# A change to a kernel

A Trainium2 kernel in raw Bass. Each change is traced through the code before it is run; then its result is given, and at the end why.

## The inputs

From the reference program:

~~~python
D_MODEL = 1024
BATCH = 1
SEQ = 256
DEPTH = 2
HEAD_DIM = 64
N_RET_HEADS = 6
N_ATTN_HEADS = 6
N_GMLP_GROUPS = 4
GMLP_GROUP_DIM = 64
RET_WIDTH = N_RET_HEADS * HEAD_DIM
ATTN_WIDTH = N_ATTN_HEADS * HEAD_DIM
GMLP_WIDTH = N_GMLP_GROUPS * GMLP_GROUP_DIM
MIX_WIDTH = RET_WIDTH + ATTN_WIDTH + GMLP_WIDTH
IN_PROJ_WIDTH = 4 * RET_WIDTH + 3 * ATTN_WIDTH + 2 * GMLP_WIDTH
RET_CHUNK = 128
GMLP_CHUNK = 128
DILATED_PATTERNS = ((128, 1), (512, 4), (2048, 16))
ROPE_THETA = 10000.0
FFN_HIDDEN = ((8 * D_MODEL + 3 * 256 - 1) // (3 * 256)) * 256
EPS = 1e-6
DEPTH_2 = 1
GRID_W = 64
CTX_LEN = 256
SSD_EXPAND = 2
D_INNER = SSD_EXPAND * D_MODEL
SSD_HEADDIM = 64
SSD_HEADS = D_INNER // SSD_HEADDIM
SSD_GROUPS = 4
SSD_STATE = 128
SSD_CONV = 5
SSD_CHUNK = 128
D_BC = SSD_GROUPS * SSD_STATE
D_XBC = D_INNER + 2 * D_BC
POOL_WINDOWS = (2, 4, 8, 16)
POOL_WIDTH = D_MODEL
POOL_GROUPS = len(POOL_WINDOWS)
POOL_GROUP_DIM = POOL_WIDTH // POOL_GROUPS
MOE_GROUPS = 4
def setup_inputs(seed=0):
    out = dict(first_inputs(seed))
    for name, value in second_inputs(seed + 1).items():
        if name != "x":
            out[name + "_2"] = value
    return out
def setup_inputs(seed=0):
    import zlib
    import numpy as np
    out = dict(_drawn_inputs(seed))
    spreads = {}
    factors = {'ctx_2': 8.0,
     'c_ctx_2': 8.0,
     'b_gate_2': 6.802,
     'conv_b_2': 57.187,
     'd_skip_2': 64.0,
     'ssd_norm_g_2': 5.235,
     'ln2_b_2': 2.971,
     'b_router_group_2': 20.561,
     'b_router_expert_2': 8.0}
    for name, (base, spread) in spreads.items():
        noise = np.random.default_rng([zlib.crc32(name.encode()), seed]).standard_normal(out[name].shape)
        drawn = base * np.exp(spread * noise) if base else spread * noise
        out[name] = __import__('jax').numpy.asarray(drawn.astype(out[name].dtype))
    for name, factor in factors.items():
        out[name] = (out[name] * factor).astype(out[name].dtype)
    return out
~~~

## The kernel

This version passes the check below. Parts that the changes do not touch are left out, as marked.

~~~python
import itertools
import numpy as np
from contextlib import ExitStack
import concourse.bass as bass
from concourse import mybir
F32 = mybir.dt.float32
F32R = mybir.dt.float32r
I32 = mybir.dt.int32
ALU = mybir.AluOpType
ACT = mybir.ActivationFunctionType
AXX = mybir.AxisListType.X
P = 128
D = 1024
# ... lines 14 to 24 left out
CST = [("ident", 128), ("ones", 128), ("tle", 128), ("tge", 128), ("tlt", 128), ("tgt", 128),
# ... lines 26 to 33 left out
def constants():
    p = np.arange(128)[:, None]
    f = np.arange(128)[None, :]
    c = {
        "ident": p == f, "ones": np.ones((128, 128)), "tle": p <= f, "tge": p >= f, "tlt": p < f, "tgt": p > f,
# ... lines 39 to 64 left out
    for k in (2, 4, 8, 16):
        m = np.ones((256, 256))
        cnt = np.ones(256)
# ... lines 68 to 75 left out
class Queue:
# ... lines 77 to 85 left out
    def wait(self, *tokens):
        for t in tokens:
            if t is None:
                continue
            if self.seen.get(id(t[0]), 0) < t[1]:
                self.seen[id(t[0])] = t[1]
                self.ops.append(("w", t[0], t[1]))
# ... lines 93 to 103 left out
    def last(self):
        return (self.sem, self.n) if self.n else None
# ... lines 106 to 120 left out
def program(nc, A, out, stage=99):
    st = ExitStack()
    with st:
        sb = lambda name, shape, dt=F32: st.enter_context(nc.sbuf_tensor(name, shape, dt))
# ... lines 125 to 130 left out
        X = sb("X", [P, 2, D])
# ... lines 132 to 140 left out
        AR = 26624
        ar_at = nc.sbuf_base + (-nc.sbuf_base) % 32
        ar = sb("arena", [P, AR])
# ... lines 144 to 148 left out
        ps = st.enter_context(nc.psum_tensor("ps", [P, 8, 512], F32))
        def C(name):
            return cst[:, co[name][0]:co[name][0] + co[name][1]]
        def view(at, *dims, rounded=False):
# ... lines 153 to 156 left out
            v = (ar_r if rounded else ar)[:, at:at + n]
# ... lines 158 to 162 left out
        ident, ones = C("ident"), C("ones")
        T = Queue("pe", sem("s_pe"))
        V = Queue("dve", sem("s_dve"))
        S = Queue("act", sem("s_act"))
        G = Queue("pool", sem("s_pool"))
# ... lines 168 to 177 left out
        class Stream:
            def __init__(self, slots, tag):
# ... lines 180 to 182 left out
                self.free = [None] * len(slots)
# ... lines 184 to 187 left out
            def send(self):
# ... lines 189 to 193 left out
                Y.wait(*(self.free[k] or ()))
# ... lines 195 to 208 left out
            def done(self, *tokens):
                self.free[self.finished % len(self.slots)] = tokens
# ... lines 211 to 214 left out
        class Split:
# ... lines 216 to 244 left out
            def split(self):
# ... lines 246 to 250 left out
                t1 = S.run(lambda e: e.activation(hi, src, ACT.Copy), self.sent[u], self.done_q.get(n - 4))
# ... lines 252 to 255 left out
                self.freed.setdefault(("part", u), []).extend([t1, t2])
                if n + 1 == len(self.quarters) or self.quarters[n + 1][0] != u:
                    self.freed[u] = self.freed[("part", u)]
# ... lines 259 to 325 left out
        def expert_stream(tag, free):
            base = [None, 1, None, 0, 2, 3, None, None]
            arena = iter([ar[:, at:at + SLOT] for at in (14336, 18432, 22528, 10240)])
            slots = [next(arena) if k is None else ring[:, k * SLOT:(k + 1) * SLOT] for k in base]
            w2 = Stream(slots, tag)
            w2.free = list(free)
# ... lines 332 to 340 left out
        class Banks:
            def __init__(self):
                self.at = 0
                self.free = [()] * 8
            def get(self):
                while self.free[self.at % 8] is None:
                    self.at += 1
                b = self.at % 8
                self.at += 1
                T.wait(*self.free[b])
                self.free[b] = None
                return b, ps[:, b, :]
            def read(self, b, *tokens):
                self.free[b] = tokens
        B = Banks()
        def mm(o, l, r, start, stop):
            T.put(lambda e: e.matmul(o, l, r, start=start, stop=stop))
        def mm_end(o, l, r, start, stop):
            return T.run(lambda e: e.matmul(o, l, r, start=start, stop=stop))
        def mm_sum(o, pairs):
            n = len(pairs)
            for i, (l, r) in enumerate(pairs[:-1]):
                mm(o, l, r, i == 0, False)
            return mm_end(o, pairs[-1][0], pairs[-1][1], n == 1, True)
        def mm3(o, l, r, start, stop):
            (lh, ll), (rh, rl) = l, r
            mm(o, lh, rh, start, False)
            mm(o, lh, rl, False, False)
            return mm_end(o, ll, rh, False, stop)
        def tr(o, i, idn=None):
            idn = ident if idn is None else idn
            return T.run(lambda e: e.transpose(o, i, idn))
        turn = [0]
        def copy(o, i, *after):
            turn[0] += 1
            if turn[0] % 2:
                return S.run(lambda e: e.activation(o, i, ACT.Copy), *after)
            return V.run(lambda e: e.tensor_copy(o, i), *after)
        def act(o, i, f, *after, **kw):
            return S.run(lambda e: e.activation(o, i, f, **kw), *after)
        def tt(q, o, a, b, op, *after):
            return q.chain(lambda e: e.tensor_tensor(o, a, b, op), *after)
        def ts(q, o, a, s1, s2, op0, op1=None, *after):
            if op1 is None:
                return q.chain(lambda e: e.tensor_scalar(o, a, s1, None, op0), *after)
            return q.chain(lambda e: e.tensor_scalar(o, a, s1, s2, op0, op1), *after)
        def stt(o, a, s, b, op0, op1, *after):
            return V.chain(lambda e: e.scalar_tensor_tensor(out=o, in0=a, scalar=s, in1=b, op0=op0, op1=op1), *after)
        def red(o, i, op, *after):
            return V.chain(lambda e: e.tensor_reduce(o, i, AXX, op), *after)
# ... lines 391 to 393 left out
        def rsqrt(o, i, scale, eps, n, *after):
            t1 = ts(V, o, i, scale, eps, ALU.mult, ALU.add, *after)
# ... lines 396 to 399 left out
        t_x = dma(S, X[:, :, :], A["x"][0].rearrange("(t p) d -> p t d", p=P))
# ... lines 401 to 425 left out
        b, bk = B.get()
        T.wait(t_cst, t_col0)
        tt_ = tr(bk[:, 0:P], colrow[:, 0, :])
# ... lines 429 to 441 left out
        def ada_units(u0, u1):
            pend = None
            for u in range(u0, u1):
                for h in range(2):
                    tw = ada_sent[2 * u + h]
                    for k in range(4 * h, 4 * h + 4):
                        for which in range(2 if u < 4 else 1):
# ... lines 449 to 452 left out
                            else:
                                t1 = stt(a, i, s_, a, ALU.mult, ALU.add, tw)
# ... lines 455 to 465 left out
        def ada_sums(u, t1):
            b, bk = B.get()
            T.wait(t1)
            if u // 2 in (2, 5):
                t2 = mm_end(bk, ones, AD[u % 2][:, 0, :], True, True)
# ... lines 471 to 473 left out
            else:
                n = 2 if u < 4 else 1
                for which in range(n):
                    for c in range(4):
                        t2 = mm_end(bk[:, 4 * which + c:4 * which + c + 1], AD[u % 2][:, which, c * P:(c + 1) * P], ones[:, 0:1], True, True)
                for which in range(n):
                    o = modc[:, 4 * u:4 * u + 4, which]
                    t3 = tt(V, o, bk[:, 4 * which:4 * which + 4], colT[:, 2, 4 * u:4 * u + 4], ALU.add, t2)
                    if u // 2 in (1, 4):
                        t3 = ts(V, o, o, 1.0, None, ALU.add)
# ... lines 484 to 490 left out
        def rope_tables():
            b, bk = B.get()
            T.wait(t_col1)
            for i in range(1, 3):
                t1 = tr(bk[:, i * P:(i + 1) * P], colrow[:, i, :])
            B.read(b, V.run(lambda e, i=bk[:, P:384].rearrange("p (a b) -> p a b", a=2): e.tensor_copy(colT[:, 1:3, :], i), t1))
            V.chain(lambda e: e.tensor_copy(posf[:, :], posi[:, :]), t_pos)
            for t in range(2):
                ts(V, rt[:, 0, t, :], C("invf"), posf[:, t:t + 1], None, ALU.mult, None, t_cst)
            MAGIC = 12582912.0
            ts(V, rt[:, 1, :, :], rt[:, 0, :, :], 1.0 / (2 * PI), MAGIC, ALU.mult, ALU.add)
            ts(V, rt[:, 1, :, :], rt[:, 1, :, :], MAGIC, None, ALU.subtract)
            for c in (C1, C2, C3):
                stt(rt[:, 0, :, :], rt[:, 1, :, :], -c, rt[:, 0, :, :], ALU.mult, ALU.add)
            ts(V, rt[:, 0, :, :], rt[:, 0, :, :], 3.1415925, -3.1415925, ALU.min, ALU.max)
            stt(rt[:, 1, :, :], rt[:, 0, :, :], -1.0, rt[:, 0, :, :], ALU.mult, ALU.max)
            t1 = ts(V, rt[:, 1, :, :], rt[:, 1, :, :], -1.0, PI / 2, ALU.mult, ALU.add)
# ... lines 508 to 513 left out
        XS = view(18304, 2, D)
        YT = view(0, 8, 256)
        Z = view(4096, 2, 3200)
        QKT = view(10496, 12, 256)
        YY = view(13568, 2, D)
        c1 = ar[:, 15616:15616 + cn1]
# ... lines 520 to 538 left out
        def transposed_tile(dst, src, t, c, *after, ncols=8, base=0):
            toks = []
            for q in range(ncols // 4):
                b, bk = B.get()
                T.wait(*after)
                for j in range(4):
                    k = 4 * q + j
                    tk = tr(bk[:, j * P:(j + 1) * P], src[:, t, k * P:(k + 1) * P])
                te = c(dst[:, 4 * q:4 * q + 4, base + t * P:base + (t + 1) * P], bk.rearrange("p (a b) -> p a b", a=4), q, tk)
# ... lines 548 to 550 left out
        def transposed(dst, src, c, n, dst_free, *after, base=0):
            toks = []
            for t in range(2):
                toks += transposed_tile(dst, src, t, lambda o, i, q, tk: c(o, i, q, tk, *dst_free), *after, ncols=n, base=base)
            return toks
        junk = [None, None]
        def inv_rms(t, at, halves, *after):
            for h, (i, tk) in enumerate(halves):
                junk[h] = t1 = act(JUNK[:, h, :], i, ACT.Square, tk, junk[h], *after, scale=1.0 / 32, accum_out=stat[:, at + h:at + h + 1])
            t1 = stt(stat[:, at + 2:at + 3], stat[:, at:at + 1], 1e-6, stat[:, at + 1:at + 2], ALU.add, ALU.add, t1)
            t1 = G.chain(lambda e: e.tensor_tensor(stat[:, at + 3:at + 4], stat[:, at + 2:at + 3], negh[:, 0:1], ALU.pow), t1, t_neg)
            return stat[:, at + 3:at + 4], t1
        def rms_scale(t, tx, *after):
            sl = lambda h: X[:, t, h * 512:(h + 1) * 512]
            r, t1 = inv_rms(t, 200 + 8 * t, [(sl(h), tx[h]) for h in range(2)])
            return ts(V, XS[:, t, :], X[:, t, :], r, None, ALU.mult, None, t1, *after)
        def rms_turn(t, g, t_xs, *after):
            toks = []
            for q in range(2):
                b, bk = B.get()
                T.wait(t_xs)
                for j in range(4):
                    tk = tr(bk[:, j * P:(j + 1) * P], XS[:, t, (4 * q + j) * P:(4 * q + j + 1) * P])
                part = lambda v: v[:, 4 * q:4 * q + 4, t * P:(t + 1) * P]
                t1 = V.run(lambda e, o=part(HTR), i=bk.rearrange("p (a b) -> p a b", a=4), s=bc(gcol(g + 4 * q, 4), P):
                           e.tensor_tensor(o, i, s, ALU.mult), tk, *after)
                B.read(b, t1)
                t2 = act(part(HTH), part(HTR), ACT.Copy, t1, *after)
                t3 = V.run(lambda e, o=part(HTL), i=part(HTR), h=part(HTH): e.tensor_tensor(o, i, h, ALU.subtract), t2, *after)
# ... lines 580 to 582 left out
        def add_normed(t, halves, slot, t_g):
            r, t1 = inv_rms(t, 216 + 8 * t, [(bk, tk) for b, bk, tk in halves])
            out = []
            for h, (b, bk, tk) in enumerate(halves):
# ... lines 587 to 594 left out
        def group_norm(v, tmp, a, bdim, st0, res, *after):
# ... lines 596 to 599 left out
            red(s0, v, ALU.add, *after)
            yield
            t1 = ts(V, s0, s0, 1.0 / 64, None, ALU.mult)
# ... lines 603 to 607 left out
            t1 = red(s1, tmp, ALU.add, t1)
            yield
            t1 = ts(V, f1, f1, 1.0 / 64, 1e-6, ALU.mult, ALU.add, t1)
# ... lines 611 to 634 left out
        def turn_heads(c0, k0, toks):
            out = []
            for t in range(2):
                for n0, n in ((0, 4), (4, 2)):
                    b, bk = B.get()
                    T.wait(toks[t])
                    for j in range(n):
                        c = c0 + (n0 + j) * P
                        tk = tr(bk[:, j * P:(j + 1) * P], Z[:, t, c:c + P])
                    te = copy(QKT[:, k0 + n0:k0 + n0 + n, t * P:(t + 1) * P], bk[:, 0:n * P].rearrange("p (a b) -> p a b", a=n), tk)
# ... lines 645 to 647 left out
        def modulated(o, i, q, tk, sc_, which, *f):
            s_ = modc[:, 8 * (sc_ + 1) + 4 * q:8 * (sc_ + 1) + 4 * q + 4, which]
            h_ = modc[:, 8 * sc_ + 4 * q:8 * sc_ + 4 * q + 4, which]
            tt(V, o, i, bc(s_, P), ALU.mult, tk, *f)
            return tt(V, o, o, bc(h_, P), ALU.add)
# ... lines 653 to 657 left out
        def turn_in(src, t, which, base, *after):
            toks = []
            for q in range(2):
                b, bk = B.get()
                T.wait(*after)
                for j in range(4):
                    tk = tr(bk[:, j * P:(j + 1) * P], src[:, t, (4 * q + j) * P:(4 * q + j + 1) * P])
                part = lambda v, q=q: v[:, 4 * q:4 * q + 4, base + t * P:base + (t + 1) * P]
                if q:
                    for j in range(4):
                        f = 4 + j
                        t1 = act(HH[:, f, base + t * P:base + (t + 1) * P], bk[:, j * P:(j + 1) * P], ACT.Identity, tk,
                                 scale=modc[:, 8 + f:9 + f, which], bias=modc[:, f:f + 1, which])
                else:
                    t1 = modulated(part(HH), bk.rearrange("p (a b) -> p a b", a=4), q, tk, 0, which)
                B.read(b, t1)
                t2 = act(part(HHH), part(HH), ACT.Copy, t1)
                toks.append((part, t1, t2))
            out = []
            for part, t1, t2 in toks:
                t3 = V.run(lambda e, o=part(HHL), i=part(HH), h=part(HHH): e.tensor_tensor(o, i, h, ALU.subtract), t2)
# ... lines 679 to 682 left out
        def layer(l, t_xs, t_arena, late):
# ... lines 684 to 688 left out
            def z_store(u, t, b, bk, te):
                c0, n = Z_UNITS[u]
                o = Z[:, t, c0:c0 + n]
                if u == 4:
                    act(o[:, 0:128], bk[:, 0:128], ACT.Copy, te, *t_arena)
                    tc = act(o[:, 128:512], bk[:, 128:512], ACT.Silu, te)
                elif u == 5:
                    act(o[:, 0:128], bk[:, 0:128], ACT.Copy, te, *t_arena)
# ... lines 697 to 721 left out
            for t in range(2):
# ... lines 723 to 726 left out
                for k in range(8):
                    w = raws[k // 4][1].rearrange("p (a b) -> p a b", a=4)
                    te = (mm if k < 7 else mm_end)(bk, HTR[:, k, t * P:(t + 1) * P], w[:, k % 4, :], k == 0, k == 7)
# ... lines 730 to 734 left out
            t_in = [T.last(), V.last(), S.last()]
# ... lines 736 to 747 left out
            for g in range(4):
                te = tr(bk[:, g * P:(g + 1) * P], WS[:, g, :])
            t_wst = tt(V, WST[:, :, :], bk.rearrange("p (a b) -> p a b", a=4),
                       C("tle").unsqueeze(1).to_broadcast([P, 4, P]), ALU.mult, te, T.last())
            B.read(b, t_wst)
            def scores(k0, q0, h, toks, causal_rows):
# ... lines 754 to 757 left out
                if causal_rows:
                    mm(bk[:, 0:128], Q[:, 0:128], K[:, 0:128], True, True)
                    te = mm_end(bk[:, 128:384], Q[:, 128:256], K[:, 0:256], True, True)
                else:
                    mm(bk[:, 0:256], K[:, 0:128], Q[:, 0:256], True, True)
                    te = mm_end(bk[:, 256:384], K[:, 128:256], Q[:, 128:256], True, True)
                return b, bk, te
            def weighted(bo, s_, c0, h):
                v0 = lambda t: Z[:, t, c0 + h * 64:c0 + h * 64 + 64]
                o = slice(h * 64, h * 64 + 64)
                mm(bo[0][1][:, o], s_[:, 0:128], v0(0), True, True)
                mm(bo[1][1][:, o], s_[:, 128:256], v0(0), True, False)
                return mm_end(bo[1][1][:, o], s_[:, 256:384], v0(1), False, True)
# ... lines 771 to 787 left out
            def att_scores(h):
# ... lines 789 to 795 left out
                t2 = ts(V, nm[:, h, :], mx[:, h, :], -0.125, None, ALU.mult)
# ... lines 797 to 800 left out
            def att_turn(h):
                b, bk = B.get()
                T.wait(att[h])
                for j in range(3):
                    t4 = tr(bk[:, j * P:(j + 1) * P], PP[:, h % 2, j * P:(j + 1) * P])
                used_p[h % 2] = t4
                att[h] = act(PT[:, h % 2, :], bk[:, 0:384], ACT.Copy, t4, used_t[h % 2])
# ... lines 808 to 825 left out
            for t, (b, bk) in enumerate(bor):
                t3 = act(YY[:, t, 0:384], bk[:, 0:384], ACT.Copy, used_s[1], *t_arena)
# ... lines 828 to 848 left out
            for t in range(2):
                for g in range(4):
                    te = mm_end(bk[:, g * P + t * 64:g * P + t * 64 + 64], WST[:, g, :],
# ... lines 852 to 859 left out
            dump(f"d_y{l}", YY[:, :, :], V.last())
            turn_y = lambda t: transposed_tile(YT, YY, t, lambda o, i, q, tk: copy(o, i, tk, *zt), ty)
# ... lines 862 to 885 left out
            zt = [T.last()]
# ... lines 887 to 889 left out
            part = lambda v, k, t: v[:, k, t * P:(t + 1) * P]
            def project(t, hooks):
                T.wait(*t_y[t])
                for k in range(8):
                    u, w = raws[k // 2]
                    for h in range(2):
                        c = (k % 2) * D + h * 512
                        te = mm_end(banks[t, h][1], part(YT, k, t), w[:, c:c + 512], k == 0, k == 7)
# ... lines 898 to 904 left out
            t_xs = [None, None]
            t_h = [None, None]
            def turn_h(t, te):
                t_h[t] = rms_turn(t, 16 + 8 * l, t_xs[t], te)
            te0 = project(0, {3: [turn_y1]})
            t_xh = add_normed(0, [banks[0, h] + (te0,) for h in range(2)], 0, t_gm)
            t_xs[0] = rms_scale(0, t_xh, *zt)
# ... lines 912 to 914 left out
            t_xs[1] = rms_scale(1, t_xh)
            row_used[0] = V.last()
# ... lines 917 to 919 left out
            free_g = [V.last(), G.last(), S.last()]
            def gate_up_raw(bk, w, c0, c1):
                for i in range(2):
                    x = w[:, i * 1024:(i + 1) * 1024].rearrange("p (a b) -> p a b", a=8)
                    te = mm_sum(bk[:, 256 * i + c0:256 * i + c1], [(x[:, k, :], HTR[:, k, c0:c1]) for k in range(8)])
                return te
            def activated(b, bk, te, c):
# ... lines 927 to 932 left out
                t3 = act(ACH[:, c, :], r, ACT.Copy, t2)
# ... lines 934 to 943 left out
            for h in range(2):
                ada_load(2 * u0 + h, T.last(), *free_g)
# ... lines 946 to 963 left out
            t_xs = [None, None]
            first, x0 = [], [None]
            def lhs_ac(k, t):
                T.wait(*t_ac[k])
                if k == 6:
                    drain(ada)
                    if l == 1 and not t_ctx:
                        t_ctx.append(dma(G, CX, A["ctx_2"][0].rearrange("(t p) d -> p t d", p=P), T.last(), V.last()))
# ... lines 972 to 978 left out
                return part(ACH, k, t), part(ACL, k, t)
            def first_down(te0):
                t_x0 = x0[0] = add_normed(0, [banks[0, h] + (te0,) for h in range(2)], 1, t_gf)
                if l == 0:
                    t_xs[0] = rms_scale(0, t_x0)
                    return lambda: first.extend(rms_turn(0, 8, t_xs[0], T.last()))
                last = len(K1.units)
                assert last % 4 == 2
                K2.freed.update({-2: K1.freed[last - 2], -1: K1.freed[last - 1]})
# ... lines 988 to 995 left out
            row_used[1] = V.last()
            if l == 0:
                t_xs[1] = rms_scale(1, t_x1)
                te1 = te
                def late(t):
                    return first if t == 0 else rms_turn(1, 8, t_xs[1], te1)
                return late, t_xs, [te, V.last(), G.last(), S.last()]
            return x0[0], t_x1, te
        xs0 = [rms_scale(t, [t_x, t_x]) for t in range(2)]
# ... lines 1005 to 1016 left out
        t_wr0 = dma(G, wr[:, :, 0:4], A["w_router_group_2"][0].rearrange("(k p) n -> p k n", p=P))
        s_wr = sem("s_wr")
        for g in range(4):
            t_wr1 = dma(G, wr[:, :, 4 + 8 * g:12 + 8 * g], A["w_router_expert_2"][0, g].rearrange("(k p) n -> p k n", p=P), s=s_wr)
        t_wr1 = (s_wr, 64)
        t_arena = []
        late, t_xs, t_arena = layer(0, xs0, t_arena, lambda t: rms_turn(t, 0, xs0[t]))
        t_x0, t_x1, te = layer(1, t_xs, t_arena, late)
        dump("d_xb1", X[:, :, :], *t_x1)
        outs = []
        def finish():
            if not outs:
                outs.append(dma(Y, out[0].rearrange("(t p) d -> p t d", p=P), X[:, :, :], V.last(), G.last()))
# ... lines 1030 to 1047 left out
        XST = view(8192, 16, 256)
# ... lines 1049 to 1056 left out
        ACST = ar[0:64, 20224:20480]
# ... lines 1058 to 1060 left out
        TCS = [view(22544, 2, 256)[:, 0, :], view(22544, 2, 256)[:, 1, :], GB[:, 0, 0:256]]
        DTT = ar[0:64, 23056:23568]
# ... lines 1063 to 1073 left out
        K2.both = False
# ... lines 1075 to 1089 left out
        V.wait(T.last(), S.last(), G.last())
# ... lines 1091 to 1096 left out
        t_tok, t_bt, t_ct, t_xs = [], [], [], []
        pend = []
        def to_tokens(c, i, tca, tcl):
            b, bk = B.get()
            T.wait(tca, tcl)
            for t in range(2):
                tk = tr(bk[:, t * P:(t + 1) * P], TCS[c % 3][:, t * P:(t + 1) * P])
            tc_used[c % 3] = tk
            n = 2
            if c < 16:
                n = 4
                for t in range(2):
                    tk = tr(bk[:, (2 + t) * P:(3 + t) * P], XST[:, c, t * P:(t + 1) * P])
            dst = XC[:, :, c * P:(c + 1) * P] if c < 16 else BCT[:, :, (c - 16) * P:(c - 15) * P]
            k1 = copy(dst, bk[:, 0:256].rearrange("p (a b) -> p a b", a=2), tk)
            t_tok.append(k1)
            k2 = None
            if c < 16:
                turn[0] += 1
                k2 = copy(XL[:, :, c * P:(c + 1) * P], bk[:, 256:512].rearrange("p (a b) -> p a b", a=2), tk)
# ... lines 1117 to 1119 left out
        def dt_project():
            b, bk, te = sequence_chunk(0)
            t1 = act(DTT, bk[0:64, :], ACT.Copy, te)
            B.read(b, t1)
            aux["dtt"] = t1
        def dt_softplus():
# ... lines 1126 to 1128 left out
            for i in range(4):
                te = tr(bk[:, i * 64:(i + 1) * 64], DTT[:, i * P:(i + 1) * P], ident[0:64, 0:64])
# ... lines 1131 to 1135 left out
            t2 = stt(sp0, dtf, -1.0, dtf, ALU.mult, ALU.min)
# ... lines 1137 to 1139 left out
            ts(V, sp0, sp1, 2.0, None, ALU.add, None, t3)
# ... lines 1141 to 1147 left out
            ts(V, sp3, sp2, 1.0 / 13, None, ALU.mult)
            for n in (11, 9, 7, 5, 3):
                yield
                stt(sp3, sp3, 1.0 / n, sp2, ALU.add, ALU.mult)
            yield
            stt(sp3, sp3, 1.0, sp1, ALU.add, ALU.mult)
            ts(V, sp0, dtf, 0.0, None, ALU.max)
            yield
            stt(dtf, sp3, 2.0, sp0, ALU.mult, ALU.add)
            ts(V, small[:, R_ALOG:R_ALOG + 64], small[:, R_ALOG:R_ALOG + 64], -1.0, None, ALU.mult, None, t_na)
# ... lines 1158 to 1160 left out
        def dt_sums():
# ... lines 1162 to 1165 left out
            for tile, d, terms in (
                    (0, f_, [("tgt", 0), ("ones", 1)]), (0, r_, [("tlt", 0)]),
                    (1, f_, [("tgt", 1)]), (1, r_, [("tlt", 1), ("ones", 0)]),
                    (2, f_, [("tle", 2)]), (2, r_, [("tge", 2), ("ones", 3)]),
                    (3, f_, [("tle", 3), ("ones", 2)]), (3, r_, [("tge", 3)])):
                te = mm_sum(bk[:, tile * 64 + d.start:tile * 64 + d.stop], [(C(n), AA[:, a, d]) for n, a in terms])
# ... lines 1172 to 1176 left out
        def dt_turn():
# ... lines 1178 to 1180 left out
            for t in range(2):
                te = tr(bk[0:64, t * P:(t + 1) * P], ACS[:, t, :])
# ... lines 1183 to 1196 left out
        def state_sum(g):
            made_w = list(xw_used)
            t_h0[g] = []
            for d in range(2):
                b, bk = B.get()
                T.wait(made_w[d])
                te = mm_sum(bk, [(BCT[:, t, g * P:(g + 1) * P], XW[:, d, t, :]) for t in range(2)])
# ... lines 1204 to 1212 left out
        def blocks(d):
            if d == 0:
                return [(0, 0, 256, C("nf"), 0), (1, 128, 256, C("nf")[:, 0:128], 256)]
            return [(1, 0, 256, C("nb"), 0), (0, 0, 128, C("nb")[:, 128:256], 256)]
        def c_by_b(groups, after):
            for g in groups:
                b, bk = B.get()
                T.wait(*t_bt, *t_ct)
                for j in range(2):
                    te = mm_end(bk[:, j * 256:(j + 1) * 256], BT[:, g, j * P:(j + 1) * P], CT[:, g, :], True, True)
# ... lines 1223 to 1228 left out
        b, bk = B.get()
        T.wait(t_r4)
        te = mm_end(bk[:, 0:16], C("half")[0:2, :], small[0:2, R_DSK:R_DSK + 16], True, True)
# ... lines 1232 to 1236 left out
        def activate():
# ... lines 1238 to 1244 left out
            (t_xs if c < 16 else t_bt if c < 20 else t_ct).append(t3)
# ... lines 1246 to 1252 left out
        for u in CONV_UNITS:
            for m in range(4):
# ... lines 1255 to 1264 left out
                t1 = act(PAD[:, i, s0:2, 2:258], bk[:, s0 * 256:512].rearrange("p (a b) -> p a b", b=256), ACT.Copy, te, pad_used[i])
# ... lines 1266 to 1268 left out
                ts(V, ca, PAD[:, i, s0:2, 0:256], wc_(0), None, ALU.mult, None, t1, ca_used[i])
                for j in range(1, 5):
                    t2 = stt(ca, PAD[:, i, s0:2, j:j + 256], wc_(j), ca, ALU.mult, ALU.add)
# ... lines 1272 to 1283 left out
        c_by_b((0, 1), [V.last(), S.last()])
        to_tokens(*pend.pop(0))
        state_weights(3)
        c_by_b((2, 3), [V.last(), S.last(), T.last()])
# ... lines 1288 to 1293 left out
        def head_spread(n):
# ... lines 1295 to 1298 left out
            te = mm_end(bk[:, 0:256], ident[0:64, col:col + 1].to_broadcast([64, P]), ACST, True, True)
# ... lines 1300 to 1324 left out
        def head_out(n):
# ... lines 1326 to 1333 left out
            mm(o, H0T[:, d, h * 64:h * 64 + 64], EA[:, i, :], d == 0, False)
            jt = (0, 1) if d == 0 else (1, 0)
            mm(o, XL[:, jt[0], h * 64:h * 64 + 64], MB[:, i, 0:256], False, False)
            part = bk[r:r + 64, 128:256] if d == 0 else bk[r:r + 64, 0:128]
            te = mm_end(part, XL[:, jt[1], h * 64:h * 64 + 64], MB[:, i, 256:384], False, d == 1)
# ... lines 1339 to 1341 left out
        def head_sum():
            c, te = sums.pop(0)
            b, bk = ybank[c]
            t1 = stt(XST[:, c, :], XST[:, c, :], dcol[:, c:c + 1], bk[:, 0:256], ALU.mult, ALU.add, te, *t_xs)
# ... lines 1346 to 1360 left out
        t_ssd = V.last()
# ... lines 1362 to 1368 left out
        first = [T.last(), S.last(), V.last(), G.last()]
        def sum_squares(n, t):
            T.wait(t)
            for j in range(2):
                te = mm_end(bks[:, 0:256], ones, SQ[:, n % 2, j, :], n == 0 and j == 0, n == 7 and j == 1)
# ... lines 1374 to 1385 left out
        K2.both = True
# ... lines 1387 to 1404 left out
        te = sum_squares(*sqs[7])
        RBC = view(16384, 1, 256)[:, 0, :]
        t1 = ts(V, RBC, bks[:, 0:256], 1.0 / 2048, 1e-5, ALU.mult, ALU.add, te)
        B.read(bss, t1)
        t1 = act(RBC, RBC, ACT.Sqrt, t1)
        V.chain(lambda e: e.reciprocal(RBC, RBC), t1)
        t_yr = []
        for c in range(16):
            t_yr.append(stt(XST[:, c, :], XST[:, c, :], gcol(64 + c, 1), RBC, ALU.mult, ALU.mult))
# ... lines 1414 to 1416 left out
        def branch_part(c):
            cs_ = slice(c, c + 4)
            t2 = act(XSH[:, cs_, :], XST[:, cs_, :], ACT.Copy, t_yr[c + 3])
# ... lines 1420 to 1446 left out
        for c2 in range(4):
            b, bk = B.get()
            T.wait(*t_u)
            for j in range(2):
                c = 2 * c2 + j
                te = mm_sum(bk[:, j * 256:(j + 1) * 256], [(U[:, t, c * P:(c + 1) * P], PM[:, c2 * 2 + t, :]) for t in range(2)])
# ... lines 1453 to 1457 left out
        for g in range(4):
            b, bk = B.get()
            T.wait(t_df[g])
            for j in range(2):
                te = mm_sum(bk[:, j * 256:(j + 1) * 256], [(PW_[:, g * 2 + k, j * P:(j + 1) * P], DF[:, g * 2 + k, :]) for k in range(2)])
# ... lines 1463 to 1468 left out
        t2 = act(YPH, YP, ACT.Copy, te, *t_yp)
# ... lines 1470 to 1478 left out
        W2.free[1] = [te]
# ... lines 1480 to 1492 left out
        W2.free[2] = [te]
# ... lines 1494 to 1500 left out
        for u in range(4):
# ... lines 1502 to 1507 left out
            t2 = act(MTH[:, cs_, :], MT[:, cs_, :], ACT.Copy, t1, branch_a)
# ... lines 1509 to 1526 left out
        last = len(K2.units)
        W2.free[3] = K2.freed[last - 2] + K2.freed[last - 1]
        W2.send()
        for k, wh, wl in kept:
            ends[1] = out_quarter(k, 1, wh, wl)
        ybanks = [banks[t, h] + (ends[t],) for t in range(2) for h in range(2)]
        W2.free[4] = W2.free[5] = [ends[1]]
        W2.free[6] = [t_mt[-1][1]]
        W2.free[7] = [ends[1]]
        for _ in range(4):
            W2.send()
        PT1 = view(8192, 2, 512)
        BN = stat[:, 160:184].rearrange("p (t a b) -> p t a b", t=2, a=2)
        MV = stat[:, 184:188].rearrange("p (t a) -> p t a", a=2)
        RV = stat[:, 188:190]
        def norm_rows(lg, lb):
            after = [V.last(), G.last()]
            return load_row(0, lg, *after), load_row(1, lb, *after)
        def layer_norm(tiles, x, t_row):
            t_g, t_l = t_row
            t0, t1 = tiles[0], tiles[-1] + 1
            for t in tiles:
                V.chain(lambda e, o=MV[:, t, :], b=BN[:, t, :, :]: e.bn_aggr(o, b))
            ta = ts(V, RV[:, t0:t1], MV[:, t0:t1, 1], 1e-5, None, ALU.add)
            ta = G.chain(lambda e, r=RV[:, t0:t1]: e.tensor_tensor(r, r, negh[:, 0:t1 - t0], ALU.pow), ta, t_neg)
            out = []
            for t in tiles:
                tb = ts(V, x[:, t, :], x[:, t, :], MV[:, t, 0:1], RV[:, t:t + 1], ALU.subtract, ALU.mult, ta)
                ends = []
                for h in range(2):
                    sl = slice(h * 512, h * 512 + 512)
                    tc = V.run(lambda e, v=x[:, t, sl], g=GB[:, 0, sl]: e.tensor_tensor(v, v, g, ALU.mult), tb, t_g)
                    q = G if h == 0 else V
                    ends.append(q.chain(lambda e, v=x[:, t, sl], g=GB[:, 1, sl]: e.tensor_tensor(v, v, g, ALU.add), tc, t_l))
                out.append(ends)
            return out
        def stats(x, t, h, *after):
            return V.chain(lambda e, o=BN[:, t, h, :], v=x[:, t, h * 512:(h + 1) * 512]: e.bn_stats(o, v), *after)
        pt_used = [None, None]
        def first_norm(t):
            for h in range(2):
                b, src, tk = ybanks[2 * t + h]
                sl = slice(h * 512, h * 512 + 512)
                t1 = V.run(lambda e, o=PT1[:, h, :], x=src, m=MG[:, 0, sl]: e.tensor_tensor(o, x, m, ALU.mult), tk, pt_used[h])
                B.read(b, t1)
                pt_used[h] = stt(X[:, t, sl], X[:, t, sl], ALPHA, PT1[:, h, :], ALU.mult, ALU.add)
                stats(X, t, h)
            return layer_norm([t], X, t_row)[0]
        t_row = norm_rows(A["ln1_g_2"][0], A["ln1_b_2"][0])
        if stage < 3:
            for t in range(2):
                first_norm(t)
            return finish()
        HM = view(0, 8, 256)
        free = [ends[1]]
        HG = view(0, 2, 8, 128)
        R = lambda at, *dims: view(2048 + at, *dims)
        ONE = view(3072, 2, 2, 128)
        PW = view(3584, 2, 2, 128)
        YA = view(4096, 2, D)
        OE = view(6144, 2, D)
        AT = view(8192, 4, 128)
        SIL = view(8704, 1, 512)[:, 0, :]
        AV = view(9216, 1, 512)[:, 0, :]
        PWT = view(9728, 2, 256)
        cnt = sb("cnt", [P, 1], I32)
        WR = small[:, 200:488].rearrange("p (k n) -> p k n", k=8)
        iota = C("iota")
        LG, D4, E4, Q4, O4 = R(0, 2, 36), R(72, 2, 4), R(80, 2, 4), R(88, 2, 4), R(96, 2, 4)
# ... lines 1596 to 1632 stand in the diff
        lg4, io = LG[:, :, 0:4], lambda n: iota[:, 0:n].unsqueeze(1).to_broadcast([P, 2, n])
        def one_hot(o, is_max, n):
            stt(is_max, is_max, -100.0, io(n), ALU.mult, ALU.add)
            red(MI, is_max, ALU.min)
            return tt(V, o, is_max, bc(MI, n), ALU.is_equal)
        red(M0, lg4, ALU.max)
        t1 = tt(V, D4, lg4, bc(M0, 4), ALU.subtract)
        t1 = act(E4, D4, ACT.Exp, t1)
        red(SG, E4, ALU.add, t1)
        V.chain(lambda e: e.reciprocal(SG, SG))
        tt(V, Q4, lg4, bc(M0, 4), ALU.is_ge)
        one_hot(O4, Q4, 4)
        ts(V, O4, O4, -1.0, -NEG, ALU.add, ALU.mult)
        tt(V, LE.rearrange("p t (g e) -> p t g e", e=8), LG[:, :, 4:36].rearrange("p t (g e) -> p t g e", e=8), bc(O4, 8), ALU.add)
        red(M1, LE, ALU.max)
        tt(V, QE, LE, bc(M1, 32), ALU.is_ge)
        one_hot(O1, QE, 32)
        stt(LE, O1, 2 * NEG, LE, ALU.mult, ALU.add)
# ... lines 1651 to 1656 stand in the diff
        V.chain(lambda e: e.reciprocal(F1, F1))
        tt(V, F1, F1, SG, ALU.mult)
        tt(V, F2, F1, EX, ALU.mult)
# ... lines 1660 to 1675 stand in the diff
            rk = RK
            if r:
                rk = RS
                ts(V, RS, RK, float(r * CAP), None, ALU.subtract)
            t_ready = V.last()
            one_used, pw_used, hg_used, pwt_used, oe_used, at_used, av_used = [[after] * 2 for _ in range(7)]
            got, mid, fin = {}, {}, {}
            def gather(p):
                i = p % 2
                one_hot_e = lambda t, s: (slice(64 * s, 64 * s + 64), rk[:, t, 2 * p + s:2 * p + s + 1], CW[:, t, 2 * p + s:2 * p + s + 1])
                for t in range(2):
                    for s in range(2):
                        sl, rank, _ = one_hot_e(t, s)
                        t1 = V.run(lambda e, o=ONE[:, i, t, sl], r=rank: e.tensor_scalar(o, iota[:, 0:64], r, None, ALU.is_equal),
                                   t_ready, *one_used[i])
                for t in range(2):
                    for s in range(2):
                        sl, rank, cw = one_hot_e(t, s)
                        t0 = V.run(lambda e, o=PW[:, i, t, sl], r=rank, c=cw: e.tensor_scalar(o, iota[:, 0:64], r, c, ALU.is_equal, ALU.mult),
                                   *pw_used[i])
                th = []
                for q in range(2):
                    b, bk = B.get()
                    T.wait(t1)
                    for j in range(4):
                        k = 4 * q + j
                        te = mm_sum(bk[:, j * P:(j + 1) * P], [(X[:, t, k * P:(k + 1) * P], ONE[:, i, t, :]) for t in range(2)])
                    o = HG[:, i, 4 * q:4 * q + 4, :]
                    if q:
                        for j in range(4):
                            f = 28 + j
                            t2 = act(HG[:, i, 4 + j, :], bk[:, j * P:(j + 1) * P], ACT.Identity, te, *hg_used[i],
                                     scale=modc[:, 8 + f:9 + f, 0], bias=modc[:, f:f + 1, 0])
                        B.read(b, t2)
                    else:
                        t2 = V.run(lambda e, o=o, x=bk.rearrange("p (a b) -> p a b", a=4), s=bc(modc[:, 32:36, 0], P):
                                   e.tensor_tensor(o, x, s, ALU.mult), te, *hg_used[i])
                        B.read(b, t2)
                        t2 = tt(V, o, o, bc(modc[:, 24:28, 0], P), ALU.add, t2)
                    th.append(t2)
                one_used[i] = [te]
                b, bk = B.get()
                T.wait(t0)
                for t in range(2):
                    te = tr(bk[:, t * P:(t + 1) * P], PW[:, i, t, :])
                pw_used[i] = [te]
                t3 = copy(PWT[:, i, :], bk[:, 0:256], te, *pwt_used[i])
                B.read(b, t3)
                got[p] = (th, t3)
            def gate_up(p):
                i = p % 2
                th, _ = got[p]
                bks = []
                for part in range(2):
                    b, bk = B.get()
                    (wa, ta), (wb, tb) = w2.take(), w2.take()
                    T.wait(ta, tb, *th)
                    for k in range(8):
                        mm(bk[0:64, :], HG[:, i, k, 0:64], wa[:, k, :], k == 0, k == 7)
                        te = (mm if k < 7 else mm_end)(bk[64:128, :], HG[:, i, k, 64:128], wb[:, k, :], k == 0, k == 7)
# ... lines 1736 to 1741 stand in the diff
                B.read(b0, t1)
                t2 = tt(V, AV, SIL, k1, ALU.mult, t1, e1, *av_used[0])
                B.read(b1, t2)
                mid[p] = t2
            def down(p):
                i = p % 2
                b, bk = B.get()
                T.wait(mid[p])
                for j in range(4):
                    te = tr(bk[:, j * P:(j + 1) * P], AV[:, j * P:(j + 1) * P])
                av_used[0] = [te]
                t1 = copy(AT, bk.rearrange("p (a b) -> p a b", a=4), te, *at_used[0])
                B.read(b, t1)
                (wa, ta), (wb, tb) = w2.take(), w2.take()
                T.wait(t1, ta, tb)
                outs = []
                for h in range(2):
                    b, bk = B.get()
                    for j in range(4):
                        mm(bk[0:64, :], AT[:, j, 0:64], wa[:, j, h * 512:(h + 1) * 512], j == 0, j == 3)
                        te = (mm if j < 3 else mm_end)(bk[64:128, :], AT[:, j, 64:128], wb[:, j, h * 512:(h + 1) * 512], j == 0, j == 3)
                    t2 = V.run(lambda e, o=OE[:, i, h * 512:(h + 1) * 512], x=bk, m=MG[:, 1, h * 512:(h + 1) * 512]:
                               e.tensor_tensor(o, x, m, ALU.mult), te, *oe_used[i])
                    B.read(b, t2)
                    outs.append(t2)
                w2.done(te)
                w2.done(te)
                at_used[0] = [te]
# ... lines 1770 to 1778 stand in the diff
                        if r == 0 and p == 0:
                            t1 = stt(y, X[:, t, h * 512:(h + 1) * 512], ALPHA, bk, ALU.mult, ALU.add, te)
# ... lines 1781 to 1792 stand in the diff
            combine(15)
        experts(0, W2, [t_hm, t_cnt, S.last(), G.last()])
        for r in range(1, ROUNDS):
            ends = [q.last() for q in engines]
            for q in engines:
                q.wait(t_cnt)
                q.enter(sem(f"s_r{r}_{q.name}"), cnt[0:1, 0:1], r * CAP)
            kept = list(B.free)
            W3 = expert_stream(f"r{r}", [ends] * 8)
            W3.begin()
            experts(r, W3, ends)
            tails = [q.last() for q in engines]
            for q in engines:
# ... lines 1806 to 1814 stand in the diff
        finish()
_INS = ["x", "positions", "g_mix_pre", "g_mix_post", "w_in", "w_s", "b_s", "w_out", "g_ffn_pre", "g_ffn_post",
        "w_gate_up", "w_down", "c_2", "ctx_2", "c_ctx_2", "w_ada_2", "b_ada_2", "w_in_2", "b_gate_2", "conv_w_2",
        "conv_b_2", "dt_bias_2", "a_log_2", "d_skip_2", "ssd_norm_g_2", "pool_w_2", "pool_scale_2", "w_branch_a_2",
        "w_branch_b_2", "w_out_2", "ln1_g_2", "ln1_b_2", "ln2_g_2", "ln2_b_2", "w_router_group_2",
        "b_router_group_2", "w_router_expert_2", "b_router_expert_2", "w_expert_gate_2", "w_expert_up_2",
        "w_expert_down_2"]
def kernel(**inputs):
    import concourse.bacc as bacc
    from concourse.bass_utils import run_bass_kernel_spmd
    nc = bacc.Bacc("TRN2", target_bir_lowering=False, num_devices=1)
    arrays = {n: np.ascontiguousarray(inputs[n]) for n in _INS}
    arrays.update(zip(("cst", "cst1", "poolm"), constants()))
    aps, feed = {}, {}
    for n, a in arrays.items():
        feed[f"in_{n}"] = a
        aps[n] = nc.dram_tensor(f"in_{n}", a.shape, mybir.dt.from_np(a.dtype), kind="ExternalInput").ap()
    out = nc.dram_tensor("out_0", (1, 256, D), F32, kind="ExternalOutput").ap()
    program(nc, aps, out)
    r = run_bass_kernel_spmd(nc, [feed], core_ids=[0])
    return r.results[0]["out_0"]
~~~

## The check

Each version is built for the chip and then run in the instruction-level simulator with its race detector on. The run must end, and the outputs must be finite and agree with the reference within bounds. A version can fail by a data race, a semaphore race, a deadlock, NaN or inf, wrong values, a read of memory that it has not written, or a refusal by the build. The simulator fills memory that was never written with NaN and refuses most reads of bytes that still belong to an earlier tile. The race detector takes semaphore waits and drains, with what follows from them, as order. Queue order serves between TensorE's matmuls and transposes, except in the row-tile case below; on another engine it does not order a compute instruction's write after an earlier compute instruction's read, whatever the distance. It also counts as data races, when nothing orders them, two engines on one PSUM bank and 32-partition quadrant, reads included; two matmuls from different row tiles of one tiling mode into one bank and quadrant; and two Pool instructions in which different Q7 cores both read or both write the same 16 partitions, the cores being counted from each operand's start partition. A wait on an engine's compute instruction covers its earlier compute instructions. Most reads of SBUF or PSUM bytes last written under another tensor's name are refused, padding included.

## Change 1, to the kernel above

~~~diff
--- before.py
+++ after.py
@@ -1596,37 +1596,31 @@
         LE, QE, O1, O2 = R(104, 2, 32), R(168, 2, 32), R(232, 2, 32), R(296, 2, 32)
         M0, MI, SG, M1, M2, EX, F1, F2 = [ar[:, 2048 + 360 + 2 * i:2048 + 362 + 2 * i] for i in range(8)]
         SEL, RK, CW, RS, CM = R(400, 2, 32), R(464, 2, 32), R(528, 2, 32), R(592, 2, 32), R(656, 1, 2)
-        LT = ar[0:36, 3072:3328]
-        t_lt = []
+        t_xs = [first_norm(t) for t in range(2)]
+        bl, bkl = B.get()
         for t in range(2):
-            t_x = first_norm(t)
             t_hm = []
             for q in range(2):
                 b, bk = B.get()
-                T.wait(*t_x, *free)
+                T.wait(*t_xs[t], *free)
                 for j in range(4):
                     tk = tr(bk[:, j * P:(j + 1) * P], X[:, t, (4 * q + j) * P:(4 * q + j + 1) * P])
-                o = HM[:, 4 * q:4 * q + 4, t * P:(t + 1) * P]
-                if q:
+                if q or t == 0:
                     for j in range(4):
-                        f = 28 + j
-                        t1 = act(HM[:, 4 + j, t * P:(t + 1) * P], bk[:, j * P:(j + 1) * P], ACT.Identity, tk, *free,
+                        f = 24 + 4 * q + j
+                        t1 = act(HM[:, 4 * q + j, t * P:(t + 1) * P], bk[:, j * P:(j + 1) * P], ACT.Identity, tk, *free,
                                  scale=modc[:, 8 + f:9 + f, 0], bias=modc[:, f:f + 1, 0])
                 else:
-                    t1 = modulated(o, bk.rearrange("p (a b) -> p a b", a=4), q, tk, 3, 0, *free)
+                    t1 = modulated(HM[:, 0:4, t * P:(t + 1) * P], bk.rearrange("p (a b) -> p a b", a=4), q, tk, 3, 0, *free)
                 B.read(b, t1)
                 t_hm.append(t1)
-            b, bk = B.get()
-            T.wait(t_wr0, t_wr1, *t_hm)
-            te = mm_sum(bk[0:36, 0:P], [(WR[:, k, :], HM[:, k, t * P:(t + 1) * P]) for k in range(8)])
-            t1 = act(LT[:, t * P:(t + 1) * P], bk[0:36, 0:P], ACT.Copy, te, *free)
-            B.read(b, t1)
-            t_lt.append(t1)
-        b, bk = B.get()
-        T.wait(*t_lt)
-        for t in range(2):
-            te = tr(bk[:, t * 36:t * 36 + 36], LT[:, t * P:(t + 1) * P], ident[0:36, 0:36])
+            T.wait(t_wr0, t_wr1)
+            for k in range(8):
+                if k % 4 == 0:
+                    T.wait(t_hm[k // 4])
+                te = (mm if k < 7 else mm_end)(bkl[:, t * 36:t * 36 + 36], HM[:, k, t * P:(t + 1) * P], WR[:, k, :], k == 0, k == 7)
         t_hm = te
+        b, bk = bl, bkl
         t1 = tt(V, LG, bk[:, 0:72].rearrange("p (a b) -> p a b", a=2),
                 small[:, R_RB:R_RB + 36].unsqueeze(1).to_broadcast([P, 2, 36]), ALU.add, te, t_r2, t_r3)
         B.read(b, t1)
@@ -1651,6 +1645,13 @@
         red(M2, LE, ALU.max)
         tt(V, QE, LE, bc(M2, 32), ALU.is_ge)
         one_hot(O2, QE, 32)
+        t1 = tt(V, SEL, O1, O2, ALU.add)
+        b, bk = B.get()
+        T.wait(t1)
+        mm_sum(bk[:, 0:32], [(C("tlt"), SEL[:, 0, :])])
+        t_rk = mm_sum(bk[:, 32:64], [(C("tlt"), SEL[:, 1, :]), (ones, SEL[:, 0, :])])
+        bc_, bkc = B.get()
+        te = mm_sum(bkc[:, 0:32], [(ones, SEL[:, 0, :]), (ones, SEL[:, 1, :])])
         t1 = tt(V, EX, M2, M1, ALU.subtract)
         t1 = act(EX, EX, ACT.Exp, t1)
         ts(V, F1, EX, 1.0, None, ALU.add, None, t1)
@@ -1660,16 +1661,11 @@
         tt(V, CW, O1, bc(F1, 32), ALU.mult)
         tt(V, QE, O2, bc(F2, 32), ALU.mult)
         tt(V, CW, CW, QE, ALU.add)
-        t1 = tt(V, SEL, O1, O2, ALU.add)
-        b, bk = B.get()
-        T.wait(t1)
-        mm_sum(bk[:, 0:32], [(C("tlt"), SEL[:, 0, :])])
-        mm_sum(bk[:, 32:64], [(C("tlt"), SEL[:, 1, :]), (ones, SEL[:, 0, :])])
-        te = mm_sum(bk[:, 64:96], [(ones, SEL[:, 0, :]), (ones, SEL[:, 1, :])])
-        stt(RK, bk[:, 0:64].rearrange("p (a b) -> p a b", a=2), 1.0, SEL, ALU.add, ALU.mult, te)
-        t1 = red(CM[:, 0, 0:1], bk[:, 64:96], ALU.max)
-        B.read(b, t1)
+        stt(RK, bk[:, 0:64].rearrange("p (a b) -> p a b", a=2), 1.0, SEL, ALU.add, ALU.mult, t_rk)
+        B.read(b, V.last())
         ts(V, RK, RK, -1.0, None, ALU.add)
+        t1 = red(CM[:, 0, 0:1], bkc[:, 0:32], ALU.max, te)
+        B.read(bc_, t1)
         t_cnt = vcopy(cnt[:, :], CM[:, 0, 0:1])
         t_row = norm_rows(A["ln2_g_2"][0], A["ln2_b_2"][0])
         def experts(r, w2, after):
@@ -1736,6 +1732,8 @@
                     w2.done(te)
                     w2.done(te)
                     bks.append((b, bk, te))
+                    if part == 0 and p:
+                        combine(p - 1)
                 hg_used[i] = [te]
                 (b0, k0, e0), (b1, k1, e1) = bks
                 t1 = act(SIL, k0, ACT.Silu, e0, V.last())
@@ -1770,9 +1768,10 @@
                 fin[p] = outs
             def combine(p):
                 i = p % 2
-                T.wait(got[p][1], *fin[p])
-                for t in range(2):
-                    for h in range(2):
+                T.wait(got[p][1])
+                for h in range(2):
+                    T.wait(fin[p][h])
+                    for t in range(2):
                         b, bk = B.get()
                         te = mm_end(bk, PWT[:, i, t * P:(t + 1) * P], OE[:, i, h * 512:(h + 1) * 512], True, True)
                         y = YA[:, t, h * 512:(h + 1) * 512]
@@ -1781,12 +1780,12 @@
                         else:
                             t1 = tt(V, y, y, bk, ALU.add, te)
                         B.read(b, t1)
+                        if p == 15:
+                            stats(YA, t, h)
                 pwt_used[i] = oe_used[i] = [te]
             gather(0)
             for p in range(16):
                 gate_up(p)
-                if p:
-                    combine(p - 1)
                 if p < 15:
                     gather(p + 1)
                 down(p)
@@ -1806,9 +1805,6 @@
                 q.wait(*tails)
                 q.leave()
             B.free = kept
-        for t in range(2):
-            for h in range(2):
-                stats(YA, t, h)
         t_out = layer_norm([0, 1], YA, t_row)
         for t in range(2):
             outs.append(dma(Y, out[0][t * P:(t + 1) * P, :], YA[:, t, :], *t_out[t]))
~~~

### Trace

1. Hunks in order.
 - Hunk 1: both `first_norm` calls move up front. Bank `bl` is held across both tiles. HM quarter (t=0, q=0) moves from V to S. The router matmul is turned round, so tokens land on partitions and LT with its transposes goes.
 - Hunks 2 and 3: SEL and the rank and count matmuls are issued earlier, with the counts in a second bank `bkc`.
 - Hunks 4 and 6: `combine(p - 1)` moves between the two parts of `gate_up(p)`.
 - Hunk 5: `combine` loops h outside t, and waits `fin[p][h]` per half.
 - Hunks 6 and 7: `stats(YA, t, h)` moves from after the rounds into `combine` at p == 15.

2. Two norms in a row. Does tile 1 overwrite something tile 0 still needs? BN, MV and RV are indexed by t: `RV[:, 0:1]` and `RV[:, 1:2]` are separate. PT1 is shared, and its writer waits `pt_used[h]`, the token of the stt that read it. GB is only read here; the ln2 rows load later after V.last() and G.last(). All four ybanks are handed back by `B.read(b, t1)` before `bl` is taken. This closes.

3. Held bank. `B.get()` sets `free[b] = None`, and later gets step over a None entry, so the four transpose banks never equal `bl`. During the loop only T touches `bl`. Its first outside reader is the V add for LG, which waits te, the k=7 matmul of t=1. V and S drain other banks meanwhile, so no two engines meet in one bank.

4. Router matmul shapes. The stationary operand is `HM[:, k, t*128:(t+1)*128]`, 128x128; the moving operand `WR[:, k, :]` is 128x36; the output `bkl[:, t*36:t*36+36]` is 128x36. The Trainium skill's TensorE page gives `lhsT.T @ rhs`, so row = token and column = logit, the layout the old transpose produced. For t=1, k=0 has start set and clears the bits of the whole bank. The PSUM page says bits are cleared and data kept. Group t=0 (columns 0 to 35) has ended and adds nothing more, so its sums survive.

5. Waits in that loop. k=0 waits `t_hm[0]`; k=4 waits `t_hm[1]`. Each token is the last of four S activations, or the final V add in `modulated`; a wait covers that engine's earlier ones. All eight HM chunks are written before being read. WR waits t_wr0 and t_wr1 as before.

6. New S quarter. f = 24 + 4q + j. For q=0, j=0: scale modc[32], bias modc[24]. `modulated(..., 3, 0)` at q=0 uses 32:36 and 24:28, so the values agree. For q=1, f=28+j as before. S writes HM chunks 0 to 3 after tk, and tk follows the V and G ends of tile 0's norm, so earlier V accesses to that arena area are ordered; `free` covers the T readers.

7. Removal of LT. Which order went with it? V's LG write at 2048 formerly followed S through t_lt. Now te follows t_hm[1] of t=1, an S token, which covers earlier S work. `t_hm = te` is now the last reader of HM, and it is handed to `experts`, so the HG writes over the same floats wait for it.

8. Early SEL. O1 and O2 are both complete after `one_hot(O2, QE, 32)`. Later lines write QE, CW, EX, F1 and F2, and neither one-hot changes. SEL's add is chained; T waits t1. Columns 0:32 form a closed group, then 32:64 starts; the first keeps its data. Is te replaced before the CM reduction? The printed lines between assign t1 only, so te still names the `bkc` matmul.

9. V reads `bk` after t_rk while T may still write `bkc`. Since `b` is held as None when `bkc` is taken, the banks differ. `B.read(b, V.last())` gives the stt just issued; `B.read(bc_, t1)` follows the reduction. Each V instruction there has a single PSUM tensor input. No bank stays held afterwards.

10. `combine(p - 1)` within `gate_up(p)`. p=0: skipped. p=1: part 0 fills and holds b0, its eight-step groups end, then combine(0) uses `got[0]` and `fin[0]`, both set by gather(0) and down(0), with each bank released after its V add. Part 1 then takes another bank. p=15 runs combine(14), and combine(15) stays after the loop. Could this deadlock? Every wait names a token already issued; w2 keeps its take, take, done, done sequence, so no slot needs a later release.

11. Buffer reuse. combine(p-1) sets pwt_used and oe_used for parity (p-1)%2 before gather(p+1) and down(p+1) of that parity, as before. The te in combine is its own local, so `hg_used[i] = [te]` takes the part 1 matmul. SIL waits V.last(), which now includes the combine adds and still covers the previous AV product that read SIL.

12. Half order. `outs` holds tokens for h=0 and h=1; the matmul for h reads exactly that half of OE after its wait. At r=0, p=0 all four YA pieces are initialised by stt, merely in another order.

13. Stats at p == 15. In round 0 each YA piece gets its last addition directly before its bn_stats, and both are chained on V. If a later round runs, it adds to YA and its own p=15 rewrites all four BN records; if skipped, the round 0 records match the unchanged YA. Is bn_aggr ordered after a skipped round? It is issued by V.chain in the main stream at the place where the chained stats read YA before. `enter`, `leave` and `chain` are left out; the first post-round read needs the same main V order. A round that runs makes V wait all tails before leaving.

14. Weighing. No new access lacks an order, and values and layouts match. The riskiest new access is bn_aggr reading BN directly after the conditional rounds, closed by its V.chain and by `q.wait(*tails)`. Next comes the held router bank, closed by the None skip and te. The forecast is a pass, with some doubt in the unseen round machinery.

Verdict before the run: it passes the check (chance of passing: 91 in 100).

### Result

The version passed the check.

## Why change 1 passed

A near version failed with a data race:

~~~text
PsumBankConflict: PSUM bank conflict (core 0): DVE READ(ps) and the earlier PE WRITE(ps) both use PSUM bank 3, partitions 0-31, and nothing orders them: the earlier instruction is PE instruction #6347 and engine DVE is only synchronized with PE instructions through #6345.
Prior Instruction I-8815 :  PE Matmult out=[dt.float32@ps_set+1600:[[4096, 128], [1, 32]]] in=[dt.float32@arena_set+2480:[[26624, 128], [1, 32]], dt.float32@cst_sb_set+128:[[1698, 128], [1, 128]]] start_tensor_calc=False stop_tensor_calc=True tile_size=(128, 128) tile_position=(0, 0)  update:S[s_pe]++1
[cut]
~~~

From that version to this one (the hunks that bear on the fault; 4 others are left out):

~~~diff
--- before.py
+++ after.py
@@ -1651,5 +1651,6 @@
         mm_sum(bk[:, 0:32], [(C("tlt"), SEL[:, 0, :])])
         t_rk = mm_sum(bk[:, 32:64], [(C("tlt"), SEL[:, 1, :]), (ones, SEL[:, 0, :])])
-        te = mm_sum(bk[:, 64:96], [(ones, SEL[:, 0, :]), (ones, SEL[:, 1, :])])
+        bc_, bkc = B.get()
+        te = mm_sum(bkc[:, 0:32], [(ones, SEL[:, 0, :]), (ones, SEL[:, 1, :])])
         t1 = tt(V, EX, M2, M1, ALU.subtract)
         t1 = act(EX, EX, ACT.Exp, t1)
@@ -1662,8 +1663,8 @@
         tt(V, CW, CW, QE, ALU.add)
         stt(RK, bk[:, 0:64].rearrange("p (a b) -> p a b", a=2), 1.0, SEL, ALU.add, ALU.mult, t_rk)
+        B.read(b, V.last())
         ts(V, RK, RK, -1.0, None, ALU.add)
-        t_ranks = V.last()
-        t1 = red(CM[:, 0, 0:1], bk[:, 64:96], ALU.max, te)
-        B.read(b, t1)
+        t1 = red(CM[:, 0, 0:1], bkc[:, 0:32], ALU.max, te)
+        B.read(bc_, t1)
         t_cnt = vcopy(cnt[:, :], CM[:, 0, 0:1])
         t_row = norm_rows(A["ln2_g_2"][0], A["ln2_b_2"][0])
~~~

The weakest place is the early rank read. `stt(RK, bk[:, 0:64]..., t_rk)` waits only for the rank sums, while two count matmuls are queued behind them. They now write `bkc`, taken by `bc_, bkc = B.get()`. The `get` that gave `b` has already moved `at` past it, and `b` is still marked None, so the banks differ. The count reader `red(CM[:, 0, 0:1], bkc[:, 0:32], ALU.max, te)` waits for te.

The near version wrote the counts to `bk[:, 64:96]`, the bank that the stt reads. Its message fits: output offset 1600 is 3 * 512 + 64, so bank 3, column 64. Input 2480 is 2048 + 400 + 32, which is `SEL[:, 1, :]`, and the instruction has stop set, so PE #6347 is the second count matmul. DVE was synchronised only through #6345, where t_rk would be. The cut message does not name the DVE instruction, but the printed code leaves only the stt: the other reader of that bank, the `red`, waits for te, which is #6347.

The deciding rule is that two engines on one PSUM bank and 32-partition quadrant need an order even at disjoint columns. The message shows it, and the Trainium skill's PSUM page states it for the chip.

The other moved pieces hold in the printed lines: the router logits stay in one held bank until te, and each `combine` half waits for its own `fin[p][h]`.

The trace in hindsight. The forecast was right. Step 9 decided it: V reads `bk` after t_rk while T may still write `bkc`, and the two banks differ. The rotation of `at` already separates them; the None mark on `b` guards against a wrap. The near run confirms that this separation matters. Step 14 ranks "bn_aggr reading BN directly after the conditional rounds" as riskiest and never lists the rank and count banks; that is a ranking, but it misses the edge the near run exposed. Step 13 rested on `enter`, `leave` and `chain`, which are left out. The pass settles its doubt, and the risk that step 14 saw in the held router bank, only for what the simulator executed; a chip was not run.

To carry over. When a reader is moved to wait for an earlier matmul group, check whether later matmuls already queued write other columns of the same PSUM bank and quadrant. If so, let the reader's wait cover them too, make them wait for the reader, or give them a different bank.
